# A change to a kernel

A Trainium2 kernel in raw Bass. Each change is traced through the code before it is run; then its result is given, and at the end why.

## The inputs

From the reference program:

~~~python
D_MODEL = 1024
BATCH = 1
SEQ = 1024
DEPTH = 1
SB_HEADS = 16
SB_HEAD_DIM = 64
SB_WIDTH = SB_HEADS * SB_HEAD_DIM
SB_BLOCK = 128
GLA_HEADS = 4
GLA_KEY_WIDTH = D_MODEL // 2
GLA_VALUE_WIDTH = D_MODEL
GLA_DK = GLA_KEY_WIDTH // GLA_HEADS
GLA_DV = GLA_VALUE_WIDTH // GLA_HEADS
GLA_GATE_RANK = 16
GLA_GATE_TAU = 16.0
GLA_CHUNK = 64
D_FF = -(-8 * D_MODEL // (3 * 256)) * 256
RMS_EPS = 1e-6
IN_SIZES = (SB_WIDTH, SB_WIDTH, SB_WIDTH,
            GLA_KEY_WIDTH, GLA_KEY_WIDTH, GLA_VALUE_WIDTH, GLA_VALUE_WIDTH, GLA_GATE_RANK,
            D_MODEL, D_MODEL)
IN_WIDTH = sum(IN_SIZES)
kernel_name = "hybrid_stickbreak_gla_gated_block"
_drawn_inputs = setup_inputs
def setup_inputs(seed: int = 0) -> dict:
    key = jax.random.key(seed)
    ks = jax.random.split(key, 16)
    f32 = jnp.float32
    nrm = lambda k, shape, fan_in: jax.random.normal(k, shape, f32) * (fan_in ** -0.5)
    gain = lambda k, shape: 1.0 + 0.02 * jax.random.normal(k, shape, f32)
    return {
        "x": jax.random.normal(ks[0], (BATCH, SEQ, D_MODEL), f32),
        "norm1_g": gain(ks[1], (DEPTH, D_MODEL)),
        "w_in": nrm(ks[2], (DEPTH, D_MODEL, IN_WIDTH), D_MODEL),
        "sb_q_norm_g": gain(ks[3], (DEPTH, SB_HEAD_DIM)),
        "sb_k_norm_g": gain(ks[4], (DEPTH, SB_HEAD_DIM)),
        "gla_gate_w2": nrm(ks[5], (DEPTH, GLA_GATE_RANK, GLA_KEY_WIDTH), GLA_GATE_RANK),
        "gla_gate_b": 0.1 * jax.random.normal(ks[6], (DEPTH, GLA_KEY_WIDTH), f32),
        "gla_out_norm_g": gain(ks[7], (DEPTH, GLA_DV)),
        "w_branch_sb": nrm(ks[8], (DEPTH, SB_WIDTH, D_MODEL), SB_WIDTH),
        "w_branch_gla": nrm(ks[9], (DEPTH, GLA_VALUE_WIDTH, D_MODEL), GLA_VALUE_WIDTH),
        "w_out": nrm(ks[10], (DEPTH, D_MODEL, D_MODEL), D_MODEL),
        "norm2_g": gain(ks[11], (DEPTH, D_MODEL)),
        "w_ffn_gate": nrm(ks[12], (DEPTH, D_MODEL, D_FF), D_MODEL),
        "w_ffn_up": nrm(ks[13], (DEPTH, D_MODEL, D_FF), D_MODEL),
        "w_ffn_down": nrm(ks[14], (DEPTH, D_FF, D_MODEL), D_FF),
    }
def setup_inputs(seed=0):
    import zlib
    import numpy as np
    out = dict(_drawn_inputs(seed))
    spreads = {}
    factors = {'norm1_g': 3.243,
     'sb_q_norm_g': 22.578,
     'sb_k_norm_g': 29.11,
     'gla_gate_b': 3.792,
     'gla_out_norm_g': 8.0,
     'norm2_g': 11.349}
    for name, (base, spread) in spreads.items():
        noise = np.random.default_rng([zlib.crc32(name.encode()), seed]).standard_normal(out[name].shape)
        drawn = base * np.exp(spread * noise) if base else spread * noise
        out[name] = __import__('jax').numpy.asarray(drawn.astype(out[name].dtype))
    for name, factor in factors.items():
        out[name] = (out[name] * factor).astype(out[name].dtype)
    return out
~~~

## The kernel

This version passes the check below. Parts that the changes do not touch are left out, as marked.

~~~python
from contextlib import ExitStack
import numpy as np
import concourse.bass as bass
from concourse import mybir
F32 = mybir.dt.float32
F32R = mybir.dt.float32r
I32 = mybir.dt.int32
BF16 = mybir.dt.bfloat16
ALU = mybir.AluOpType
ACT = mybir.ActivationFunctionType
AX_X = mybir.AxisListType.X
ds = bass.ds
P = 128
S = 1024
D = 1024
KT = D // P
TT = S // P
HALF = 512
NH = S // HALF
EPS = 1e-6
# ... lines 21 to 23 left out
LR = 16
LR_LOW = 32
LR_COLS = 48
TAU = 16.0
FF = 2816
SBQ, SBK, SBV = 0, 1024, 2048
GLQ, GLK, GLV, GLR, GLLR = 3072, 3584, 4096, 5120, 6144
GATE = 6160
def need(eng, sem, value):
    if isinstance(value, int) and value <= 0:
        return
    eng.wait_ge(sem, value)
class Chain:
    def __init__(self, eng, sem):
        self.eng, self.sem, self.base, self.n = eng, sem, 0, 0
    def enter(self, base):
        self.base, self.n = base, 0
    def link(self, ins):
        self.n += 1
        ins.then_inc(self.sem, 1)
        self.eng.wait_ge(self.sem, self.base + self.n)
# ... lines 45 to 48 left out
class Weights:
    def __init__(self, nc, ctx, name, ring):
        self.nc, self.ring, self.base = nc, ring, 0
        sb = lambda n, dt: ctx.enter_context(nc.sbuf_tensor(f"{name}_{n}", [P, ring, D], dt))
        sem = lambda n: ctx.enter_context(nc.semaphore(f"{name}_{n}"))
# ... lines 54 to 58 left out
    def prime_pool(self, pool):
        self.nc.gpsimd.memset(self.ones[:], 1.0).then_inc(self.rounded, 1)
        pool.wait_ge(self.rounded, 1)
        pool.sem_inc(self.ready, self.ring)
# ... lines 63 to 67 left out
    def load(self, sp, lot, step, src):
        s = step % self.ring
        need(sp, self.ready, self.base + lot + step + 1)
        dst = self.raw[:, s, :].rearrange("p (k c) -> p k c", k=src.shape[1])
        sp.dma_start(dst, src).then_inc(self.loaded[s], 16)
    def split(self, pool, lot, step, done=None):
        s = step % self.ring
        raw, hi, lo = self.raw[:, s, :], self.hi[:, s, :], self.lo[:, s, :]
        pool.wait_ge(self.loaded[s], ((self.base + lot) // self.ring + step // self.ring + 1) * 16)
        if done is not None:
            pool.wait_ge(*done)
        self.nc.gpsimd.tensor_tensor(hi[:, 0:64], raw[:, 0:64], self.ones[:], ALU.mult)
        self.nc.gpsimd.tensor_scalar(hi[:, 64:D], raw[:, 64:D], 1.0, 0.0, ALU.mult, ALU.add).then_inc(self.rounded, 1)
        pool.wait_ge(self.rounded, self.base + lot + step + 2)
        for at in (slice(0, D // 2), slice(D // 2, D)):
            ins = self.nc.gpsimd.tensor_tensor(lo[:, at], raw[:, at], hi[:, at], ALU.subtract)
        ins.then_inc(self.ready, 1)
# ... lines 85 to 88 left out
def weight_cols(w, col):
    return w.rearrange("(k p) c -> p k c", p=P)[:, :, ds(col, P)]
def project_part(nc, acc, wt, xt, half, part, parts):
    (w_hi, w_lo), (x_hi, x_lo) = wt, xt
    steps = [(a, b, k) for a, b in ((w_hi, x_hi), (w_hi, x_lo), (w_lo, x_hi)) for k in range(KT)]
    per = len(steps) // parts
    ins = None
    for n in range(part * per, (part + 1) * per):
        a, b, k = steps[n]
        ins = nc.tensor.matmul(acc, a[:, k, :], b[:, k, half * HALF:(half + 1) * HALF],
                               start=(n == 0), stop=(n == len(steps) - 1))
    return ins
def constants(nc, ctx):
    sb = lambda n, shape, dt: ctx.enter_context(nc.sbuf_tensor(n, shape, dt))
    c = {
        "ident": sb("ident", [P, P], F32), "ident_b": sb("ident_b", [P, P], BF16),
# ... lines 105 to 107 left out
CONSTANTS = 6
def make_constants(nc, pool, c, made):
    chain = Chain(pool, made)
    for name in ("ident", "ident_b", "not_before"):
        chain.link(nc.gpsimd.memset(c[name][:], 0.0))
        if name in ("ident", "ident_b"):
            chain.link(nc.gpsimd.affine_select(out=c[name][:], in_=c[name][:], compare_op=ALU.not_equal,
                                               fill=1.0, base=0, pattern=[[-1, P]], channel_multiplier=1))
    chain.link(nc.gpsimd.affine_select(out=c["not_before"][:], in_=c["not_before"][:],
                                       compare_op=ALU.is_gt, fill=-1e30, base=0, pattern=[[-1, P]],
                                       channel_multiplier=1))
    assert chain.n == CONSTANTS
def rsqrt_guess(nc, chain, ms, y):
    chain.link(nc.vector.tensor_scalar(y.bitcast(I32), ms.bitcast(I32), -0.5, 1597463007.0, ALU.mult, ALU.add))
    chain.link(nc.vector.tensor_scalar(ms, ms, -0.5, None, ALU.mult))
def rsqrt_newton(nc, chain, ms, y, u):
    chain.link(nc.vector.tensor_tensor(u, y, y, ALU.mult))
    chain.link(nc.vector.tensor_tensor(u, u, ms, ALU.mult))
    chain.link(nc.vector.scalar_tensor_tensor(y, u, 1.5, y, ALU.add, ALU.mult))
def rsqrt(nc, chain, ms, y, u):
# ... lines 128 to 232 stand in the diff
WEIGHT_STEPS = [(hh, g, j) for hh in range(2) for g in range(NH) for j in range(4 * g + 4)]
WEIGHT_SLOT = list(range(6, 10)) + list(range(11, 31))
NSC, NWT = len(SCORE_STEPS), len(WEIGHT_STEPS)
# ... lines 236 to 254 left out
def stick_breaking(nc, c, hT, w_in, qk_gains, osb_t, gates_t, W, following, ot, ot_out, ot_read, ogla_t, z0, y, y_in):
    with ExitStack() as ctx:
        sb = lambda n, shape, dt: ctx.enter_context(nc.sbuf_tensor(f"sb_{n}", shape, dt))
        ps = lambda n, shape: ctx.enter_context(nc.psum_tensor(f"sb_{n}", shape, F32))
        sem = lambda n: ctx.enter_context(nc.semaphore(f"sb_{n}"))
# ... lines 260 to 267 left out
        ms = sb("ms", [P, 2, TT * 2], F32)
# ... lines 269 to 273 left out
        steps = k_rs[:].rearrange("p t c -> p (t c)")
        ends = sb("ends", [SB_DH, 2, TT], F32)
        v = sb("v", [P, TT, 2, 2, SB_DH], F32R)
        rows = [sb(f"rows{g}", [P, 4, HALF * (g + 1)], F32) for g in range(NH)]
# ... lines 278 to 281 left out
        G = [ps(f"g{h}", [P, HALF]) for h in range(NH)]
        Z = [z0, ps("z1", [P, S])]
        T = ps("t", [P, HALF])
        O = ps("o", [P, HALF])
        g_loaded, gains_made = sem("g_loaded"), sem("gains_made")
        g_done = [sem(f"g_done{h}") for h in range(NH)]
        g_free = [sem(f"g_free{h}") for h in range(NH)]
# ... lines 289 to 300 left out
        t_done = sem("t_done")
# ... lines 302 to 309 left out
        dve_step = sem("dve_step")
# ... lines 311 to 326 left out
        with nc.Block() as block:
            @block.sync
            def _(sp):
# ... lines 330 to 393 left out
            def _(pool):
                W.split(pool, 0, 1)
                W.split(pool, 0, 2, (g_done[1], 1))
                W.split(pool, 0, 3, (g_done[1], 3))
                W.split(pool, 0, 4, (g_done[1], 6))
                def body(it, last):
                    if last:
                        splits = {0: (5, 0), LAST_FILL[7] + 2: (6, 1), LAST_FILL[15] + 2: (7, 2)}
                    else:
                        splits = {0: (5, 0), 10: (6, 1), 19: (7, 3), 25: (8, 6)}
                    for s in range(SLOTS):
                        if s in splits:
                            step, uses = splits[s]
                            W.split(pool, units(it), step, (g_done[1], g_uses(it) + uses))
                rounds(pool, PAIRS, body)
# ... lines 409 to 412 left out
                def fill(it_units, step, eighth, use):
                    half, part = eighth // 4, eighth % 4
                    if eighth == 0:
                        W.take(pe, it_units, step)
                    if part == 0:
                        pe.wait_ge(g_free[half], use + 1)
                    ins = project_part(nc, G[half][:], W.tile(step), hT, half, part, 4)
                    if part == 3:
                        ins.then_inc(g_done[half], 1)
# ... lines 422 to 438 left out
                        ins = nc.tensor.transpose(Z[1][:, j * P:(j + 1) * P], steps[:, j * P:(j + 1) * P], c["ident"][:])
# ... lines 440 to 542 left out
                def square(half, use):
                    act.wait_ge(g_done[half], use + 1)
                    nc.scalar.activation(sq[:, half, :], G[half][:], ACT.Square, scale=SB_DH ** -0.5).then_inc(sq_ready, 1)
# ... lines 546 to 635 left out
            def _(dve):
# ... lines 637 to 644 left out
                def copy_k(prep, half, use):
                    dve.wait_ge(sq_ready, 4 * prep + half + 1)
                    nc.vector.tensor_copy(k_new[:, half * HALF:(half + 1) * HALF], G[half][:]
                                          ).then_inc(g_free[half], 1)
# ... lines 649 to 687 left out
                def sum_o(it, e, g):
# ... lines 689 to 693 left out
                    for tb in range(4 * g, 4 * g + 4):
                        at = slice((tb - 4 * g) * P, (tb - 4 * g + 1) * P)
                        ins = nc.vector.scalar_tensor_tensor(ot[e * SB_DH:(e + 1) * SB_DH, tb * P:(tb + 1) * P],
# ... lines 697 to 791 left out
GLA_UNITS = 6
GLA_TILES = GLA_UNITS * (GLA_HEADS + 1)
GLA_TASKS = 9
GLA_T = CHUNKS + 8
GLA_CHAIN = 25
O_SLOT = (24, 26, 30, 31)
V_SLOT_GLA = (34, 35, 36, 37)
# ... lines 799 to 805 stand in the diff
        sem = lambda n: ctx.enter_context(nc.semaphore(f"gla_{n}"))
        lr_raw, lr_both = sb("lr_raw", [P, KT, LR]), sb("lr_both", [P, KT, LR_COLS], F32R)
        lr_st = sb("lr_st", [P, S], F32R)
        w2_raw, w2_st = [sb(n, [P, GLA_HEADS * GLA_DK], dt) for n, dt in (("w2_raw", F32), ("w2_st", F32R))]
        w2_h = sb("w2_h", [P, GLA_DK], F32R)
        gb_all, gb_h = sb("gb_all", [P, GLA_HEADS]), sb("gb_h", [P, 1])
        og = sb("og", [P, 2])
        mask = sb("mask", [P, LEVELS, P])
# ... lines 814 to 819 stand in the diff
        E = sb("e", [P, 2, S])
        decay = sb("decay", [P, 2, S])
        lr_t, lr_part = C[0:LR, :], decay[0:LR, 0, :]
        dec = sb("dec", [P, CHUNKS])
        vt = sb("vt", [P, 2, S])
        V = sb("v", [P, CHUNKS, GLA_DV])
        RT = sb("rt", [P, 2, S])
        masked = E[:, 0, :].rearrange("p (l i) -> p l i", l=LEVELS)
        sc = sb("sc", [P, 2, P])
        kt = sb("kt", [P, 2, P])
        state = sb("state", [P, GLA_DV])
# ... lines 831 to 841 stand in the diff
        cleared = sem("cleared")
        w2_split = sem("w2_split")
        lr_half, lr_high, lr_stacked = sem("lr_half"), sem("lr_high"), sem("lr_stacked")
        g_done = [sem(f"g_done{h}") for h in range(NH)]
        g_free = [sem(f"g_free{h}") for h in range(NH)]
# ... lines 847 to 855 left out
        t_done, t_free = sem("t_done"), sem("t_free")
        o_done, o_free = sem("o_done"), sem("o_free")
        ssq_ready = sem("ssq_ready")
# ... lines 859 to 862 left out
        dve_step = sem("dve_step")
# ... lines 864 to 868 left out
        N_LAST_GATES = 6
        def blocks(t, half):
            return t.rearrange("p (b a h) -> p b a h", a=2, h=half)
# ... lines 872 to 877 stand in the diff
                for n in range(4):
                    sp.dma_start(w2_raw[32 * n:32 * n + LR, :], w2).then_inc(small_loaded, 16)
                for dst, src in ((gb_all, gate_b), (og, out_gain)):
                    for n in range(dst.shape[1]):
                        sp.dma_start(dst[:, n:n + 1], src[:, n * P:(n + 1) * P].rearrange("a p -> p a")
                                     ).then_inc(small_loaded, 16)
                cols = [(GLQ, GLA_DK), (GLK, GLA_DK), (GLV, GLA_DV), (GLV + P, GLA_DV), (GLR, GLA_DV), (GLR + P, GLA_DV)]
# ... lines 885 to 887 left out
                def body(it, last):
                    for n, (col, width) in enumerate(cols):
                        src = GATE + (10 + n) * P if last else it * width + (col + width)
# ... lines 891 to 896 left out
                    if last:
                        for n in range(2):
                            W.load(sp, GLA_TILES, n, following[n])
                rounds(sp, GLA_HEADS, body)
                sp.wait_ge(o_out, 16 * 4 * GLA_HEADS)
                for half in range(NH):
# ... lines 903 to 911 stand in the diff
                chain.link(nc.gpsimd.memset(keep[:], 1.0))
                chain.link(nc.gpsimd.memset(keep[:].rearrange("p (c t) -> p c t", t=P)[:, :, 0:1], 0.0))
                for lv in range(LEVELS - 1):
                    half = 1 << lv
                    second = blocks(mask[:, lv, :], half)[:, :, 1, :]
                    chain.link(nc.gpsimd.memset(second, 1.0))
# ... lines 918 to 935 left out
            def _(pe):
                def fill(lot, step, eighth, use):
                    half, part = eighth // 4, eighth % 4
                    if eighth == 0:
                        W.take(pe, lot, step)
                    if part == 0:
                        pe.wait_ge(g_free[half], use + 1)
                    ins = project_part(nc, G[half][:], W.tile(step), hT, half, part, 4)
                    if part == 3:
                        ins.then_inc(g_done[half], 1)
                def transpose_v(n, use):
# ... lines 947 to 950 left out
                        ins = nc.tensor.transpose(T[:, q * P:(q + 1) * P], vt[:, d, j * P:(j + 1) * P], c["ident"][:])
                    ins.then_inc(t_done, 1)
                def logits(prep, use):
                    pe.wait_ge(w2_ready, prep + 1)
                    pe.wait_ge(s_free, use + 1)
                    flat = SC[:].rearrange("p l i -> p (l i)")
                    for half in range(NH):
                        at = slice(half * HALF, (half + 1) * HALF)
                        ins = nc.tensor.matmul(flat[:, at], w2_h[:], lr_st[:, at], start=True, stop=True)
                    ins.then_inc(s_done, 1)
                def next_logits(prep, half, use):
                    pe.wait_ge(w2_ready, prep + 1)
# ... lines 963 to 989 stand in the diff
                    at = slice(ch * P, (ch + 1) * P)
                    pe.wait_ge(t_free, t_uses(it) + ch)
                    nc.tensor.transpose(T[:, 0:P], k_out[:, at], c["ident"][:]).then_inc(t_done, 1)
                    pe.wait_ge(s_free, s_uses(it) + ch + 1)
                    for lv in range(LEVELS - 1):
                        nc.tensor.matmul(SC[:, lv, :], X[:, lv, at], X[:, lv, at], start=True, stop=True)
# ... lines 996 to 1040 left out
            def _(act):
# ... lines 1042 to 1051 left out
                def copy_v(n, use):
                    d, cg = n // 2, n % 2
                    act.wait_ge(t_done, use + 1)
                    nc.scalar.copy(V[:, 4 * cg:4 * cg + 4, d * P:(d + 1) * P],
                                   T[:].rearrange("p (j n) -> p j n", j=4)).then_inc(t_free, 1)
                def log_sigmoid(prep, use):
# ... lines 1058 to 1061 left out
                    nc.scalar.activation(e, e, ACT.Exp, scale=-1.0).then_inc(abs_ready, 1)
                    act.wait_ge(abs_ready, 2 * prep + 2)
                    nc.scalar.activation(e, e, ACT.Ln, bias=1.0).then_inc(log_ready, 1)
                def next_abs(prep, half, use):
                    act.wait_ge(g_done[half], use + 1)
                    nc.scalar.activation(decay[:, 0, half * HALF:(half + 1) * HALF], G[half][:], ACT.Abs, bias=gb_h[:]
                                         ).then_inc(abs_ready, 1)
                def next_exp(prep):
                    act.wait_ge(abs_ready, abs_uses(prep) + 2)
                    nc.scalar.activation(decay[:, 0, :], decay[:, 0, :], ACT.Exp, scale=-1.0).then_inc(abs_ready, 1)
# ... lines 1072 to 1074 left out
                def exponential(prep, task):
                    act.wait_ge(d_ready, GLA_TASKS * prep + task + 1)
                    e = E[:, task % 2, :]
                    if task == 0:
                        nc.scalar.activation(dec[:], C[:].rearrange("p (c t) -> p c t", t=P)[:, :, P - 1],
# ... lines 1080 to 1091 stand in the diff
                    nc.scalar.copy(lr_st[64:64 + LR, at], lr_t[:, at]).then_inc(lr_stacked, 1)
                log_sigmoid(0, 0)
                for task in range(GLA_TASKS):
# ... lines 1095 to 1106 left out
                def copy_kt(it, ch):
                    act.wait_ge(t_done, t_uses(it) + ch + 1)
                    nc.scalar.copy(kt[:, ch % 2, :], T[:, 0:P]).then_inc(t_free, 1)
                def copy_o(it, ch):
                    act.wait_ge(o_done, CHUNKS * it + ch + 1)
                    nc.scalar.copy(obuf[:, ch, :], O[ch % 2][:, 0:GLA_DV]).then_inc(o_free, 1)
                    act.wait_ge(o_free, CHUNKS * it + ch + 3)
                    act.wait_ge(ssq_ready, CHUNKS * it + ch + 1)
                    nc.scalar.activation(junk, obuf[:, ch, :], ACT.Square,
                                         accum_out=ssq[:, ch:ch + 1]).then_inc(ssq_ready, 1)
# ... lines 1117 to 1166 left out
                rounds(act, GLA_HEADS, body)
            @block.vector
            def _(dve):
# ... lines 1170 to 1175 stand in the diff
                nc.vector.tensor_tensor(lr_both[:, :, LR_LOW:LR_COLS], lr_raw[:], lr_both[:, :, 0:LR], ALU.subtract
                                        ).then_inc(lr_split, 1)
                nc.vector.tensor_copy(w2_st[:], w2_raw[:]).then_inc(w2_split, 1)
                dve.wait_ge(w2_split, 1)
                nc.vector.tensor_tensor(w2_st[64:P, :], w2_raw[64:P, :], w2_st[64:P, :], ALU.subtract).then_inc(w2_split, 1)
                dve.wait_ge(w2_split, 2)
                def stack_low_rank(half):
                    at = slice(half * HALF, (half + 1) * HALF)
                    dve.wait_ge(lr_half, half + 1)
                    nc.vector.tensor_tensor(lr_t[:, at], G[half][0:LR, :], lr_part[:, at], ALU.add).then_inc(g_free[half], 1)
                    dve.wait_ge(g_free[half], 3)
                    dve.wait_ge(lr_high, half + 1)
                    for row in (LR_LOW, 64 + LR_LOW):
                        nc.vector.tensor_tensor(lr_st[row:row + LR, at], lr_t[:, at], lr_st[0:LR, at], ALU.subtract
                                                ).then_inc(lr_stacked, 1)
                def copy_q(half, use):
                    dve.wait_ge(g_done[half], use + 1)
                    nc.vector.tensor_scalar(q_new[:, half * HALF:(half + 1) * HALF], G[half][:], GLA_DK ** -0.5,
                                            None, ALU.mult).then_inc(g_free[half], 1)
                def copy_k(half, use):
                    dve.wait_ge(g_done[half], use + 1)
                    nc.vector.tensor_copy(k_new[:, half * HALF:(half + 1) * HALF], G[half][:]
                                          ).then_inc(g_free[half], 1)
# ... lines 1199 to 1225 left out
                def exponents(prep, task):
# ... lines 1227 to 1238 left out
                    nc.vector.tensor_tensor(eb[:, :, 1, :], cb[:, :, 1, :], mid, ALU.subtract).then_inc(d_ready, 1)
                def factors(prep, task):
                    dve.wait_ge(e_ready, GLA_TASKS * prep + task + 1)
                    e = E[:, task % 2, :]
                    if task == 0:
                        ins = nc.vector.tensor_tensor(q_in[:], q_new[:], e, ALU.mult)
                    elif task == 1:
                        ins = nc.vector.tensor_tensor(k_out[:], k_new[:], e, ALU.mult)
                    else:
# ... lines 1248 to 1250 left out
                        ins = nc.vector.tensor_tensor(xb[:, :, 1, :], eb[:, :, 1, :], blocks(q_new[:], half)[:, :, 1, :],
# ... lines 1252 to 1255 left out
                    nc.vector.tensor_copy(k_diag[:], k_new[:])
                def gate_r(it, d):
                    dve.wait_ge(r_sig, 2 * it + d + 1)
# ... lines 1259 to 1270 stand in the diff
                diagonal()
                for task in range(GLA_TASKS):
                    if task + 1 < GLA_TASKS:
                        exponents(0, task + 1)
                    factors(0, task)
                first = chain.n
                def mask_scores(it, ch):
                    dve.wait_ge(s_done, s_uses(it) + ch + 1)
                    nc.vector.tensor_tensor(masked, SC[:], mask[:], ALU.mult).then_inc(s_free, 1)
# ... lines 1280 to 1288 left out
                def update(it, ch):
# ... lines 1290 to 1292 left out
                    else:
                        dve.wait_ge(st_free, (CHUNKS - 1) * it + ch + 1)
                        ins = nc.vector.scalar_tensor_tensor(state[:], state[:], dec[:, ch:ch + 1], ST[:, 0:GLA_DV],
                                                             ALU.mult, ALU.add)
                    ins.then_inc(st_free, 1)
                def root_o(it, cg):
                    dve.wait_ge(ssq_ready, CHUNKS * it + (4 * cg + 5))
                    at = slice(4 * cg, 4 * cg + 4)
                    ms, y, u = stat[:, 0, at], stat[:, 1, at], stat[:, 2, at]
# ... lines 1302 to 1364 left out
    at = t % (TT // 2)
# ... lines 1366 to 1370 left out
def merge_and_project(nc, o_t, osb_out, gates_t, weights, w_out, x, y, y_in, gla_parts, gla_acc, W, merged, ssq, next_gain, gain_in,
# ... lines 1372 to 1377 left out
    with ExitStack() as ctx:
        sb = lambda n, shape, dt=F32: ctx.enter_context(nc.sbuf_tensor(f"mp_{n}", shape, dt))
        sem = lambda n: ctx.enter_context(nc.semaphore(f"mp_{n}"))
# ... lines 1381 to 1384 left out
        ps = lambda n: ctx.enter_context(nc.psum_tensor(f"mp_{n}", [P, HALF], F32))
# ... lines 1386 to 1389 left out
        hi_done, lo_done = sem("hi_done"), sem("lo_done")
        x_loaded = sem("x_loaded")
# ... lines 1392 to 1398 left out
        dve_step = sem("dve_step")
        weighted = sem("weighted")
        scaled = sem("scaled")
# ... lines 1402 to 1444 left out
            def _(pool):
                def step(i, u, last):
                    j = 2 * i + u
                    for n, done in enumerate((base(j) - NH * SB_STEP, base(j), base(j) + NH)):
                        W.split(pool, 6 * i, 2 + 3 * u + n, (pe_done, done))
                    if last:
                        W.split(pool, 6 * i, 5 + 3 * u, (pe_done, base(j) + 2 * NH))
                        pool.wait_ge(gain_in, 16)
                        for t in range(POOL_WEIGHTED):
                            pool.wait_ge(out_free, tile_done(t))
                            rows, gain, dst = by_quarter(y[:, t, :]), by_quarter(gain_all[:]), xg_tile(xg, t)
                            for x in range(2):
                                ins = nc.gpsimd.tensor_tensor(dst[:, x], rows[:, x], gain[:, x], ALU.mult)
                            ins.then_inc(weighted, 1)
                steps(pool, lambda: None, step)
# ... lines 1460 to 1473 left out
                def square(t):
                    act.wait_ge(out_free, 4 + OUTS * (LAST - 1) + NH * (t + 1))
                    act.wait_ge(*((sq_done, t) if t else (m_split, NH * KT)))
                    nc.scalar.activation(merged[:], y[:, t, :], ACT.Square, accum_out=ssq[:, t:t + 1]).then_inc(sq_done, 1)
                def scale(t):
                    act.wait_ge(dve_step, ROOT_CHAIN)
                    act.wait_ge(weighted, t + 1)
                    nc.scalar.activation(xg_tile(xg, t), xg_tile(xg, t), ACT.Copy, scale=roots[:, TT + t:TT + t + 1]
                                         ).then_inc(scaled, 1)
# ... lines 1483 to 1625 left out
def norm_and_feed_forward(nc, c, ssq, y, g_all, xg, work, raw_g, raw_in, w_gate, w_up, w_down, out):
# ... lines 1627 to 1638 left out
    G, U = 0, 1
    with ExitStack() as ctx:
        sb = lambda n, shape, dt=F32, stack=ctx: stack.enter_context(nc.sbuf_tensor(f"ff_{n}", shape, dt))
        sem = lambda n: ctx.enter_context(nc.semaphore(f"ff_{n}"))
# ... lines 1643 to 1668 left out
        dve_step = sem("dve_step")
# ... lines 1670 to 1699 left out
        first = lambda chunk: SLOTS_PER * chunk
        d_first = lambda chunk: SLOTS_PER * chunk + NP
        ring = lambda n: (NP + n) % RING
        with nc.Block() as block:
# ... lines 1704 to 1729 left out
                def low(slot, m, p, count):
                    pool.wait_ge(w_high, count)
                    nc.gpsimd.tensor_tensor(w_lo[slot][:], operand(m, p), w_hi[slot][:], ALU.subtract
                                            ).then_inc(w_ready, 1)
# ... lines 1734 to 1800 left out
                def scale(tile):
                    root = work[:, TT + tile:TT + tile + 1]
                    nc.scalar.activation(xg_tile(xg, tile), xg_tile(xg, tile), ACT.Copy, scale=root).then_inc(rows_scaled, 1)
# ... lines 1804 to 1821 left out
                def high(slot, n, ch):
                    m, p = n % 2, ORDER[n // 2]
                    if p == P1 or p == P2 or p == P4:
                        act.wait_ge(raw_loaded[m], 16 * ch + 16)
                    else:
                        act.wait_ge(s_made, 8 * ch + {P3: 7 + m, P5: 2 * m + 2, P6: 5 + m, P7: 2 * m + 1}[p])
                    nc.scalar.copy(w_hi[slot][:], operand(m, p)).then_inc(w_high, 1)
# ... lines 1829 to 1900 left out
            def _(dve):
# ... lines 1902 to 1996 left out
                ms, root, u_tmp = [work[:, n * TT:(n + 1) * TT][:, late] for n in range(3)]
# ... lines 1998 to 2013 left out
            def _(pe):
                def flip(bank, tile, x):
                    for q in range(KH):
                        ins = nc.tensor.transpose(tr[bank][:, q, :], xg_tile(xg, tile)[:, x, q, :], c["ident"][:])
# ... lines 2018 to 2037 left out
                def gate_up(ch, slot, at, norm=False):
                    for n, p in enumerate(ORDER):
                        for m in (G, U):
# ... lines 2041 to 2049 left out
                            bank = {P1: X, P2: A, P3: E, P5: Y, P6: X, P7: X, P4: X}[p][m]
# ... lines 2051 to 2063 left out
                def down_block(ch):
                    for n, (nh, t) in enumerate(D_GROUPS):
# ... lines 2066 to 2072 left out
                        rows = slice(t % 4 * P, (t % 4 + 1) * P)
# ... lines 2074 to 2089 left out
def layer(nc, x, norm1_g, w_in, sb_q_norm_g, sb_k_norm_g, gla_gate_w2, gla_gate_b, gla_out_norm_g,
          w_branch_sb, w_branch_gla, w_out, norm2_g, w_ffn_gate, w_ffn_up, w_ffn_down, out):
    scratch = lambda n, rows: nc.dram_tensor(n, [rows, S], F32, kind="Internal").ap()
    osb_t, ogla_t = scratch("osb_t", D), scratch("ogla_t", D)
    gates_t = scratch("gates_t", 2 * D)
    with ExitStack() as ctx:
        sb = lambda stack, n, shape, dt=F32: stack.enter_context(nc.sbuf_tensor(n, shape, dt))
        c = constants(nc, ctx)
        ssq = sb(ctx, "ssq", [P, TT])
        roots = sb(ctx, "roots", [P, 64])
        raw_in = ctx.enter_context(nc.semaphore("raw_in"))
        gain_in = ctx.enter_context(nc.semaphore("gain_in"))
# ... lines 2102 to 2104 left out
        with ExitStack() as branches:
            W = Weights(nc, branches, "w", 2)
            g_all = sb(branches, "g_all", [P, D])
            ot = g_all
            ot_out = branches.enter_context(nc.semaphore("sb_ot_out"))
            ot_read = branches.enter_context(nc.semaphore("gla_ot_read"))
            with ExitStack() as heads:
# ... lines 2112 to 2123 stand in the diff
                y_in = branches.enter_context(nc.semaphore("y_in"))
                stick_breaking(nc, c, hT, w_in[0], (sb_q_norm_g, sb_k_norm_g), osb_t, gates_t, W,
                               [weight_cols(w, 0) for w in branch_weights[::-1]], ot, ot_out, ot_read,
                               ogla_t, z0, y, y_in)
                W.next_phase(SB_TILES)
                sb(heads, "y_place", [P, TT, D])
                with ExitStack() as place:
                    sb(place, "below_xg", [P, KT // 2, S])
                    xg = sb(place, "xg", [P, 2, 2, KT // 2, HALF])
# ... lines 2133 to 2149 left out
~~~

## The check

Each version is built for the chip and then run in the instruction-level simulator with its race detector on. The run must end, and the outputs must be finite and agree with the reference within bounds. A version can fail by a data race, a semaphore race, a deadlock, NaN or inf, wrong values, a read of memory that it has not written, or a refusal by the build. The simulator fills memory that was never written with NaN and refuses most reads of bytes that still belong to an earlier tile. The race detector takes semaphore waits and drains, with what follows from them, as order. Queue order serves between TensorE's matmuls and transposes, except in the row-tile case below; on another engine it does not order a compute instruction's write after an earlier compute instruction's read, whatever the distance. It also counts as data races, when nothing orders them, two engines on one PSUM bank and 32-partition quadrant, reads included; two matmuls from different row tiles of one tiling mode into one bank and quadrant; and two Pool instructions in which different Q7 cores both read or both write the same 16 partitions, the cores being counted from each operand's start partition. A wait on an engine's compute instruction covers its earlier compute instructions. Most reads of SBUF or PSUM bytes last written under another tensor's name are refused, padding included.

## Change 1, to the kernel above

~~~diff
--- before.py
+++ after.py
@@ -128,105 +128,6 @@
     rsqrt_guess(nc, chain, ms, y)
     for _ in range(3):
         rsqrt_newton(nc, chain, ms, y, u)
-def norm_transposed(nc, c, name, src, x, g_all, ssq, gain, hT, W, following):
-    h_hi, h_lo = hT
-    groups = [range(2), range(2, 5), range(5, TT)]
-    ahead = 3
-    BANKS = 8
-    with ExitStack() as ctx:
-        sb = lambda n, shape, dt=F32: ctx.enter_context(nc.sbuf_tensor(f"{name}_{n}", shape, dt))
-        sem = lambda n: ctx.enter_context(nc.semaphore(f"{name}_{n}"))
-        xg = sb("xg", [P, TT, D])
-        junk = sb("junk", [P, 2, D])
-        work = sb("work", [P, 3, TT])
-        bank = [ctx.enter_context(nc.psum_tensor(f"{name}_t{i}", [P, 4, P], F32)) for i in range(BANKS)]
-        x_loaded = [sem(f"x_loaded{i}") for i in range(TT)]
-        g_loaded = sem("g_loaded")
-        ssq_ready = sem("ssq_ready")
-        xg_ready = sem("xg_ready")
-        dve_step = sem("dve_step")
-        t_done = sem("t_done")
-        hi_done = sem("hi_done")
-        lo_done = sem("lo_done")
-        const_made = sem("const_made")
-        def block_of(t, i, half):
-            return t[:, 4 * half:4 * half + 4, i * P:(i + 1) * P]
-        with nc.Block() as block:
-            @block.sync
-            def _(sp):
-                for i in range(TT):
-                    sp.dma_start(x[:, i, :], src[i * P:(i + 1) * P, :]).then_inc(x_loaded[i], 16)
-                    if i == 1:
-                        sp.dma_start(g_all[:], gain[0].partition_broadcast(P)).then_inc(g_loaded, 16)
-                for n, w in enumerate(following):
-                    W.load(sp, 0, n, w)
-            @block.scalar
-            def _(act):
-                def square(i):
-                    act.wait_ge(x_loaded[i], 16)
-                    if i > 1:
-                        act.wait_ge(ssq_ready, i - 1)
-                    nc.scalar.activation(junk[:, i % 2, :], x[:, i, :], ACT.Square,
-                                         accum_out=ssq[:, i:i + 1]).then_inc(ssq_ready, 1)
-                def high(i):
-                    for half in range(2):
-                        act.wait_ge(t_done, 2 * i + half + 1)
-                        nc.scalar.copy(block_of(h_hi, i, half), bank[(2 * i + half) % BANKS][:]).then_inc(hi_done, 1)
-                for i in range(5):
-                    square(i)
-                high(0)
-                square(5)
-                high(1)
-                square(6)
-                square(7)
-                for i in range(2, TT):
-                    high(i)
-            @block.gpsimd
-            def _(pool):
-                make_constants(nc, pool, c, const_made)
-                W.prime_pool(pool)
-                pool.wait_ge(xg_ready, TT)
-                W.split(pool, 0, 0)
-            @block.vector
-            def _(dve):
-                chain = Chain(dve, dve_step)
-                dve.sem_inc(lo_done, BANKS)
-                def root(tiles):
-                    at = slice(tiles[0], tiles[-1] + 1)
-                    dve.wait_ge(ssq_ready, tiles[-1] + 1)
-                    ms, y, u = work[:, 0, at], work[:, 1, at], work[:, 2, at]
-                    chain.link(nc.vector.tensor_scalar(ms, ssq[:, at], 1.0 / D, EPS, ALU.mult, ALU.add))
-                    rsqrt(nc, chain, ms, y, u)
-                def scale(i):
-                    if i == 0:
-                        dve.wait_ge(g_loaded, 16)
-                    nc.vector.scalar_tensor_tensor(xg[:, i, :], x[:, i, :], work[:, 1, i:i + 1], g_all[:],
-                                                   ALU.mult, ALU.mult).then_inc(xg_ready, 1)
-                def low(i):
-                    for half in range(2):
-                        dve.wait_ge(hi_done, 2 * i + half + 1)
-                        nc.vector.tensor_tensor(block_of(h_lo, i, half), bank[(2 * i + half) % BANKS][:],
-                                                block_of(h_hi, i, half), ALU.subtract).then_inc(lo_done, 1)
-                for i in range(TT + ahead):
-                    for tiles in groups:
-                        if i == tiles[0]:
-                            root(tiles)
-                    if i < TT:
-                        scale(i)
-                    if i >= ahead:
-                        low(i - ahead)
-            @block.tensor
-            def _(pe):
-                pe.wait_ge(const_made, CONSTANTS)
-                for i in range(TT):
-                    pe.wait_ge(xg_ready, i + 1)
-                    for half in range(2):
-                        u = (2 * i + half) % BANKS
-                        pe.wait_ge(lo_done, 2 * i + half + 1)
-                        for q in range(4):
-                            k = 4 * half + q
-                            ins = nc.tensor.transpose(bank[u][:, q, :], xg[:, i, k * P:(k + 1) * P], c["ident"][:])
-                        ins.then_inc(t_done, 1)
 SLOTS = 32
 SCORE_SLOT = [0, 1, 2, 3, 4, 5, 6, 7, 9, 11, 12, 13, 14, 15, 16, 17]
 SCORE_STEPS = [(hh, tb) for hh in range(2) for tb in range(TT)]
@@ -799,7 +700,11 @@
 LOGIT_SLOT = (6, 9)
 EXP_SLOT = (26, 30, 32, 35, 37, 38, 40, 41, 43)
 N_MADE = 3 + 3 * (LEVELS - 1) + 1
-def linear_attention(nc, c, hT, w_in, w2, gate_b, out_gain, ogla_t, gates_t, W, following, tail, tail_out):
+def norm_and_linear_attention(nc, c, hT, x, x_ssq, x_gain, w_in, w2, gate_b, out_gain, ogla_t, gates_t, W, first_tiles,
+                              following, tail, tail_out):
+    h_hi, h_lo = hT
+    GROUPS = NH * KT
+    ROW_HALF = TT // NH
     with ExitStack() as ctx:
         sb = lambda n, shape, dt=F32: ctx.enter_context(nc.sbuf_tensor(f"gla_{n}", shape, dt))
         ps = lambda n, shape: ctx.enter_context(nc.psum_tensor(f"gla_{n}", shape, F32))
@@ -814,6 +719,8 @@
         keep = sb("keep", [P, S], BF16)
         q_new, k_new = sb("q_new", [P, S]), sb("k_new", [P, S])
         q_diag, k_diag = sb("q_diag", [P, S]), sb("k_diag", [P, S])
+        with ExitStack() as place:
+            rows = place.enter_context(nc.sbuf_tensor("norm1_rows", [P, TT, D], F32))
         X = sb("x", [P, LEVELS - 1, S])
         q_in, k_out = sb("q_in", [P, S]), sb("k_out", [P, S])
         C = sb("c", [P, S])
@@ -831,11 +738,22 @@
         obuf = sb("obuf", [P, CHUNKS, GLA_DV])
         junk = E[:, 1, 0:GLA_DV]
         ssq, stat = sb("ssq", [P, CHUNKS]), sb("stat", [P, 3, CHUNKS])
+        x_work, x_g = sb("x_work", [P, 3, TT]), sb("x_g", [P, KT])
+        g_rows = sb("g_rows", [KT, P])
+        x_junk = obuf[:].rearrange("p (i c) d -> p i (c d)", i=2)
         G = [ps(f"g{h}", [P, HALF]) for h in range(NH)]
         SC = ps("s", [P, LEVELS, P])
         O = [ps(f"o{b}", [P, HALF]) for b in range(2)]
         ST = ps("st", [P, HALF])
         T = ps("t", [P, HALF])
+        flat_sc = SC[:].rearrange("p l i -> p (l i)")
+        turn = [O[0][:], O[1][:], ST[:], T[:], flat_sc[:, 0:HALF], flat_sc[:, HALF:S]]
+        x_loaded = [sem(f"x_loaded{i}") for i in range(TT)]
+        x_gain_in, x_gain_turned, x_gain_ready = sem("x_gain_in"), sem("x_gain_turned"), sem("x_gain_ready")
+        squared, scaled = sem("squared"), sem("scaled")
+        turned, h_high, h_split = sem("turned"), sem("h_high"), sem("h_split")
+        x_step = sem("x_step")
+        const_made = sem("const_made")
         small_loaded = sem("small_loaded")
         made = sem("made")
         lr_split = sem("lr_split")
@@ -872,6 +790,16 @@
         with nc.Block() as block:
             @block.sync
             def _(sp):
+                def load_row(i):
+                    sp.dma_start(rows[:, i, :], x[i * P:(i + 1) * P, :]).then_inc(x_loaded[i], 16)
+                load_row(0)
+                sp.dma_start(g_rows[:], x_gain[0].rearrange("(k p) -> k p", p=P)).then_inc(x_gain_in, 16)
+                for i in range(1, ROW_HALF):
+                    load_row(i)
+                W.load(sp, 0, 0, first_tiles[0])
+                for i in range(ROW_HALF, TT):
+                    load_row(i)
+                W.load(sp, 0, 1, first_tiles[1])
                 sp.dma_start(lr_raw[:], w_in.rearrange("(k p) c -> p k c", p=P)[:, :, GLLR:GLLR + LR]
                              ).then_inc(small_loaded, 16)
                 sp.wait_ge(cleared, 1)
@@ -903,9 +831,12 @@
                     sp.wait_ge(gate_out[half], 16 * (N_LAST_GATES - 1))
             @block.gpsimd
             def _(pool):
+                make_constants(nc, pool, c, const_made)
+                W.prime_pool(pool)
                 nc.gpsimd.memset(w2_raw[:], 0.0).then_inc(cleared, 1)
                 nc.gpsimd.memset(lr_st[:].bitcast(F32), 0.0).then_inc(cleared, 1)
                 nc.gpsimd.memset(lr_both[:, :, LR:LR_LOW].bitcast(F32), 0.0).then_inc(cleared, 1)
+                W.split(pool, 0, 0, (scaled, ROW_HALF))
                 W.split(pool, 0, 1)
                 chain = Chain(pool, made)
                 chain.link(nc.gpsimd.memset(mask[:], 0.0))
@@ -963,27 +894,49 @@
                     pe.wait_ge(g_free[half], use + 1)
                     at = slice(half * HALF, (half + 1) * HALF)
                     nc.tensor.matmul(G[half][:], w2_h[:], lr_st[:, at], start=True, stop=True).then_inc(g_done[half], 1)
-                def low_rank():
+                def turn_rows(half):
+                    pe.wait_ge(scaled, ROW_HALF * (half + 1))
+                    for k in range(KT):
+                        n = KT * half + k
+                        need(pe, h_split, n - len(turn) + 1)
+                        for i in range(ROW_HALF):
+                            ins = nc.tensor.transpose(turn[n % len(turn)][:, i * P:(i + 1) * P],
+                                                      rows[:, ROW_HALF * half + i, k * P:(k + 1) * P], c["ident"][:])
+                        ins.then_inc(turned, 1)
+                def low_rank(half):
                     pe.wait_ge(cleared, 3)
                     pe.wait_ge(lr_split, 2)
-                    for half in range(NH):
-                        pe.wait_ge(g_free[half], 2)
-                        steps = [(part, k) for part in hT for k in range(KT)]
-                        for n, (part, k) in enumerate(steps):
-                            ins = nc.tensor.matmul(G[half][0:LR_COLS, :], lr_both[:, k, :],
-                                                   part[:, k, half * HALF:(half + 1) * HALF],
-                                                   start=(n == 0), stop=(n == len(steps) - 1))
-                        ins.then_inc(g_done[half], 1)
-                for n in range(GLA_UNITS):
+                    pe.wait_ge(g_free[half], 2)
+                    steps = [(part, k) for part in hT for k in range(KT)]
+                    for n, (part, k) in enumerate(steps):
+                        ins = nc.tensor.matmul(G[half][0:LR_COLS, :], lr_both[:, k, :],
+                                               part[:, k, half * HALF:(half + 1) * HALF],
+                                               start=(n == 0), stop=(n == len(steps) - 1))
+                    ins.then_inc(g_done[half], 1)
+                def fill_half(n, half):
+                    for eighth in range(4 * half, 4 * half + 4):
+                        fill(0, n, eighth, n + (n > 0))
+                pe.wait_ge(const_made, CONSTANTS)
+                pe.wait_ge(x_gain_in, 16)
+                nc.tensor.transpose(turn[-1][:, 0:KT], g_rows[:], c["ident"][0:KT, 0:KT]).then_inc(x_gain_turned, 1)
+                pe.wait_ge(x_gain_ready, 1)
+                turn_rows(0)
+                pe.wait_ge(h_split, KT)
+                fill_half(0, 0)
+                turn_rows(1)
+                low_rank(0)
+                pe.wait_ge(h_split, GROUPS)
+                fill_half(0, 1)
+                fill_half(1, 0)
+                low_rank(1)
+                fill_half(1, 1)
+                pe.wait_ge(lr_stacked, 3 * NH)
+                logits(0, 0)
+                for n in range(2, GLA_UNITS):
                     for eighth in range(8):
-                        fill(0, n, eighth, n + (n > 0))
+                        fill(0, n, eighth, n + 1)
                         if n == 5 and eighth % 2 == 0:
                             transpose_v(eighth // 2, eighth // 2)
-                    if n == 0:
-                        low_rank()
-                    if n == 1:
-                        pe.wait_ge(lr_stacked, 3 * NH)
-                        logits(0, 0)
                 def scores(it, ch):
                     if ch == 0:
                         pe.wait_ge(f_ready, GLA_TASKS * (it + 1))
@@ -1080,12 +1033,26 @@
                                              ACT.Exp, scale=1.0 / TAU)
                     nc.scalar.activation(e, C[:] if task == 0 else e, ACT.Exp,
                                          scale=1.0 / TAU).then_inc(e_ready, 1)
+                def square(i):
+                    act.wait_ge(x_loaded[i], 16)
+                    need(act, squared, i - 1)
+                    nc.scalar.activation(x_junk[:, i % 2, :], rows[:, i, :], ACT.Square,
+                                         accum_out=x_ssq[:, i:i + 1]).then_inc(squared, 1)
+                def high(n):
+                    half, k = n // KT, n % KT
+                    act.wait_ge(turned, n + 1)
+                    nc.scalar.activation(h_hi[:, k, half * HALF:(half + 1) * HALF], turn[n % len(turn)], ACT.Copy,
+                                         scale=x_g[:, k:k + 1]).then_inc(h_high, 1)
+                for i in range(TT):
+                    square(i)
+                act.wait_ge(x_gain_ready, 1)
+                for n in range(GROUPS):
+                    high(n)
+                act.wait_ge(cleared, 2)
                 for half in range(NH):
                     act.wait_ge(g_done[half], 2)
                     nc.scalar.copy(lr_part[:, half * HALF:(half + 1) * HALF], G[half][LR_LOW:LR_LOW + LR, :]
                                    ).then_inc(lr_half, 1)
-                act.wait_ge(cleared, 2)
-                for half in range(NH):
                     at = slice(half * HALF, (half + 1) * HALF)
                     act.wait_ge(g_free[half], 3)
                     nc.scalar.copy(lr_st[0:LR, at], lr_t[:, at]).then_inc(lr_high, 1)
@@ -1170,6 +1137,33 @@
                 chain = Chain(dve, dve_step)
                 for sem_ in (g_free[0], g_free[1], s_free, st_free):
                     dve.sem_inc(sem_, 1)
+                x_chain = Chain(dve, x_step)
+                def root(half):
+                    at = slice(ROW_HALF * half, ROW_HALF * (half + 1))
+                    dve.wait_ge(squared, ROW_HALF * (half + 1))
+                    ms, y, u = x_work[:, 0, at], x_work[:, 1, at], x_work[:, 2, at]
+                    x_chain.link(nc.vector.tensor_scalar(ms, x_ssq[:, at], 1.0 / D, EPS, ALU.mult, ALU.add))
+                    rsqrt(nc, x_chain, ms, y, u)
+                def scale(i):
+                    nc.vector.tensor_scalar(rows[:, i, :], rows[:, i, :], x_work[:, 1, i:i + 1], None, ALU.mult
+                                            ).then_inc(scaled, 1)
+                def low(n):
+                    half, k = n // KT, n % KT
+                    at = slice(half * HALF, (half + 1) * HALF)
+                    dve.wait_ge(h_high, n + 1)
+                    if n == 0:
+                        dve.wait_ge(x_gain_ready, 1)
+                    nc.vector.scalar_tensor_tensor(h_lo[:, k, at], turn[n % len(turn)], x_g[:, k:k + 1], h_hi[:, k, at],
+                                                   ALU.mult, ALU.subtract).then_inc(h_split, 1)
+                dve.wait_ge(x_gain_turned, 1)
+                nc.vector.tensor_copy(x_g[:], turn[-1][:, 0:KT]).then_inc(x_gain_ready, 1)
+                for half in range(NH):
+                    root(half)
+                    for i in range(ROW_HALF * half, ROW_HALF * (half + 1)):
+                        scale(i)
+                    if half == 0:
+                        for n in range(KT):
+                            low(n)
                 dve.wait_ge(small_loaded, 16 * (5 + GLA_HEADS + 2))
                 nc.vector.tensor_copy(lr_both[:, :, 0:LR], lr_raw[:]).then_inc(lr_split, 1)
                 dve.wait_ge(lr_split, 1)
@@ -1259,12 +1253,14 @@
                     nc.vector.scalar_tensor_tensor(RT[:, d, :], RT[:, d, :], og[:, d:d + 1], vt[:, d, :], ALU.mult,
                                                    ALU.mult).then_inc(r_ready, 1)
                 head_gate(0)
-                for half in range(NH):
-                    copy_q(half, 0)
-                for half in range(NH):
-                    stack_low_rank(half)
-                for half in range(NH):
-                    copy_k(half, 2)
+                copy_q(0, 0)
+                for n in range(KT, GROUPS):
+                    low(n)
+                stack_low_rank(0)
+                copy_q(1, 0)
+                copy_k(0, 2)
+                stack_low_rank(1)
+                copy_k(1, 2)
                 dve.wait_ge(made, N_MADE)
                 chain.enter(0)
                 cumulate(0, 0)
@@ -2112,12 +2108,9 @@
                 hT = [sb(heads, f"h1_{n}", [P, KT, S], F32R) for n in ("hi", "lo")]
                 with ExitStack() as place:
                     y = sb(place, "y", [P, TT, D])
-                with ExitStack() as first:
-                    x_sb = sb(first, "x_sb", [P, TT, D])
-                    norm_transposed(nc, c, "norm1", x[0], x_sb, g_all, ssq, norm1_g, hT, W,
-                                    [weight_cols(w_in[0], col) for col in (GLQ, GLK)])
-                linear_attention(nc, c, hT, w_in[0], gla_gate_w2[0], gla_gate_b, gla_out_norm_g, ogla_t, gates_t, W,
-                                 [weight_cols(w_in[0], col) for col in (SBK, SBQ)], ot, ot_read)
+                norm_and_linear_attention(nc, c, hT, x[0], ssq, norm1_g, w_in[0], gla_gate_w2[0], gla_gate_b, gla_out_norm_g,
+                                          ogla_t, gates_t, W, [weight_cols(w_in[0], col) for col in (GLQ, GLK)],
+                                          [weight_cols(w_in[0], col) for col in (SBK, SBQ)], ot, ot_read)
                 W.next_phase(GLA_TILES)
                 branch_weights = w_branch_sb[0], w_branch_gla[0]
                 z0 = heads.enter_context(nc.psum_tensor("z0", [P, S], F32))
~~~

### Trace

1. Hunks in order.
 - `norm_transposed` is removed, with its block, eight banks and semaphores.
 - `linear_attention` becomes `norm_and_linear_attention`, with `GROUPS` = 16 and `ROW_HALF` = 4.
 - `rows` [P, 8, 1024] F32 is placed and released just before `X`.
 - New small tensors are `x_work`, `x_g` and `g_rows`; `x_junk` is a view of `obuf`; `turn` is six banks over O, ST, T and SC; 18 semaphores are added.
 - SP loads rows, the gain and weight tiles 0 and 1.
 - Pool makes the constants, primes W, clears, then splits tile 0 after `(scaled, ROW_HALF)`.
 - PE gets `turn_rows`, a per-half `low_rank` and half fills.
 - ACT gets `square` and `high`, and its low-rank copies merge into one loop.
 - DVE gets `root`, `scale`, `low` and a new order of the G consumers.
 - The call site drops `x_sb`.

2. Overlay. `flat_sc[:, HALF:S]` needs LEVELS*128 = 1024, so LEVELS = 8. `X` is 7*4096 = 28672 bytes and `q_in` is 4096, 32768 together, exactly the size of `rows`. `k_out`, `C`, `E` and `decay` lie beyond it. Can X be written while rows are still read? The DVE writes X and q_in in `factors`, behind `e_ready`, which follows the logits. PE issues `logits(0, 0)` after both `turn_rows`, and its matmuls complete in program order, so the printed writers are ordered. Pool lines 918 to 935 are left out. `rows` is read only after its own DMA, under its own name.

3. Space. Growth is 96 + 32 + 512 = 640 bytes. The visible tensors before the change sum to roughly 222.7 kB: hT 65536, W about 24.8 k, X 28672 and the rest. Adding 640 gives about 223.3 kB against 229376 active. Some allocations are unseen, so the exact total cannot be formed. The old sum already passed and the growth is small. PSUM is G 2 + SC 2 + O 2 + ST 1 + T 1 = 8 banks, unchanged.

4. Gain. `g_rows` is [8, 128] and its DMA adds 16 to `x_gain_in`. PE waits for that and for `const_made`, then transposes with an 8x8 identity into `turn[-1][:, 0:8]`, shape [128, 8]. DVE waits `x_gain_turned` and copies to `x_g`. PE waits `x_gain_ready` before any turn, so the first reuse of bank 5 (n = 5) is ordered. ACT waits it before `high`. The operands are legal: PE writes PSUM, and DVE reads it.

5. SP and Pool start. `prime_pool` raises `ready` to 2. Load 0 needs 1 and load 1 needs 2. SP then loads lr_raw and waits `cleared` 1. Pool clears before it waits on `scaled` 4, so no cycle arises there. `small_loaded` reaches 16*(1+4+4+2) = 176, equal to 16*(5+4+2).

6. Squares. For i = 0 and 1 `need` returns at once. For i = 2 it waits `squared` 1, so slot 0 is free; for i = 7 it waits 6, so square(5) is complete. `x_junk` views 8*256 elements as [2, 1024], which fits. The later `copy_o` is ACT writing the same bytes. `high(8)` waits turned 9, which follows scaled 8, which follows squared 8, so all eight squares are complete well before it.

7. Roots and scales. `root(0)` waits squared 4 and `root(1)` waits 8. `x_chain` has its own semaphore `x_step` and its count simply continues through the second root. The last Newton link waits for y before `scale` reads `x_work[:, 1, i:i+1]`, which matters because the Trainium skill's VectorE page says the DRAIN does not make a scalar operand safe. `scale(i)` writes rows in place with identical start addresses, so the two-port half-and-half order reads each element before its own write. ACT's read of each row is covered by `squared`.

8. Turn ring. For n = 0 to 5 no wait is made. For n = 6 PE waits h_split 1, so low(0) has read bank 0; low(0) waited h_high 1, so ACT's read is done too. For n = 8 it needs 3; for n = 15 it needs 10, so low(9) is done, and it used 9 % 6 = 3, as does 15 % 6. ACT and DVE never share a bank at once: low(n) waits h_high n+1, and other banks carry later n. No PSUM collision appears.

9. Values. Transpose i of group n reads `rows[:, 4*half+i, k*P:...]` into columns i*128, and `high` writes h_hi at k, half*512. That is the transposed layout. h_hi is the rounded turn*g, and h_lo is turn*g minus h_hi, with one PSUM input in the DVE instruction. `ACT.Copy` with a pointer scale matches the meaning in the skill's ScalarE page.

10. Does the split DVE order deadlock? PE does turn_rows(0), then h_split 8, then `fill_half(0, 0)` with g_free[0] at 1, giving g_done[0] = 1. DVE has finished low(0..7), root(1), scales, lr_both and w2 work, then head_gate(0), whose body is left out, then `copy_q(0, 0)`, giving g_free[0] = 2. It then does low(8..15). PE in `turn_rows(1)` stalls at n = 14 for h_split 9, which is low(8); that needs turned 9, already issued. So both move.

11. `low_rank(0)` needs cleared 3, lr_split 2 and g_free[0] 2, all met. It reads the first-half columns, covered by h_split 8. g_done[0] = 2, and ACT, after high(15), copies lr_part and raises lr_half to 1. DVE adds, making g_free[0] = 3; ACT waits 3 and writes lr_st, then DVE subtracts after lr_high 1. The `cleared` 2 wait stands before these ACT copies, so the memset of lr_st is ordered.

12. PE then waits h_split 16 and does `fill_half(0, 1)`: g_done[1] = 1. DVE `copy_q(1, 0)` makes g_free[1] = 2. `fill_half(1, 0)` has use 2 and needs g_free[0] 3, met; g_done[0] = 3 and copy_k(0, 2) follows. `low_rank(1)` needs g_free[1] 2; g_done[1] = 2; ACT half 1; stack makes 3. `fill_half(1, 1)` needs 3, gives g_done[1] = 3, and copy_k(1, 2) makes 4. `lr_stacked` totals 3 per half, 6, as PE waits. At n = 2, use 3 needs g_free 4, met.

13. W reuse. Would a later split overwrite tile 0 or 1 early? Tile 0's last read is the fill behind g_done[1] = 1 and tile 1's is behind g_done[1] = 3, the same values the old order gave, since low_rank(1) still supplies the 2. `W.take` runs only at eighth 0, once per tile, in order.

14. Later use of the turn banks. `logits(0, 0)` writes SC after PE has waited h_split 16, so every ACT and DVE read of the six banks is complete, despite s_free and t_free being pre-credited. ST and O come later still. The DVE operands in `stack_low_rank` with two SBUF inputs both start in quadrant 0, so the quadrant hang does not apply.

15. Removed waits. Constants used later sit behind this block's end, and PE's own use is behind `const_made`. `g_all` is no longer loaded here; it serves as `ot`, and the new code reads the gain through `x_g` only. The 18 semaphores replace those of a phase that no longer exists; the exact total is unseen.

16. Weighing. No printed line gives a race, cycle, wrong index or unwritten read. The riskiest new access is `rows` under X and q_in; it is closed by program order on PE before `logits(0, 0)` and the chain to `factors`. The remaining doubt lies in unseen head_gate, Pool lines and the space margin. The forecast is a pass.

Verdict before the run: it passes the check (chance of passing: 85 in 100).

### Result

The version passed the check. It also gave the right result on a Trainium2 chip.

## Why change 1 passed

A near version deadlocked:

~~~text
DeadlockException: Deadlock detected!
simulate(): machine quiescent with 50 timeline(s) still parked — deadlock:
  core 0 I-2080: parked on SemWait { wait: SyncWait { sync_type: semaphore, id: 135, ant_name: Some("gla_g_done1"), wait_mode: sem_ge_imm, wait_value: Some(2), wait_reg: None }, receive_overhead_ns: 8 }
  core 0 I-2582: parked on SemWait { wait: SyncWait { sync_type: semaphore, id: 132, ant_name: Some("gla_lr_high"), wait_mode: sem_ge_imm, wait_value: Some(1), wait_reg: None }, receive_overhead_ns: 7 }
[cut]
~~~

From that version to this one:

~~~diff
--- before.py
+++ after.py
@@ -1049,10 +1049,9 @@
                 for n in range(GROUPS):
                     high(n)
+                act.wait_ge(cleared, 2)
                 for half in range(NH):
                     act.wait_ge(g_done[half], 2)
                     nc.scalar.copy(lr_part[:, half * HALF:(half + 1) * HALF], G[half][LR_LOW:LR_LOW + LR, :]
                                    ).then_inc(lr_half, 1)
-                act.wait_ge(cleared, 2)
-                for half in range(NH):
                     at = slice(half * HALF, (half + 1) * HALF)
                     act.wait_ge(g_free[half], 3)
~~~

The new DVE order most easily breaks at the low-rank stacking. `stack_low_rank(0)` waits `lr_high` 1 before `copy_q(1, 0)` raises `g_free[1]` to 2, and PE's `low_rank(1)` needs that 2 to bring `g_done[1]` to 2. ACT must therefore finish half 0's high copy before it asks for half 1. The single loop does so: after `act.wait_ge(g_done[half], 2)` and the `lr_part` copy it reaches `nc.scalar.copy(lr_st[0:LR, at], lr_t[:, at]).then_inc(lr_high, 1)` for half 0. `act.wait_ge(cleared, 2)` stands ahead of the loop and still orders the memset of `lr_st`.

The near version had two loops. ACT waited for `g_done[1]` to reach 2 before any `lr_high` increment. The message shows both printed ends: I-2080 parked on `gla_g_done1` at 2, likely ACT, and I-2582 parked on `gla_lr_high` at 1, likely DVE in `stack_low_rank(0)`. PE's wait on `g_free[1]` closes the cycle by the code; its line is not in the printed part of the message. The deciding rule comes from the code: each engine takes its waits in program order. The two-loop form suited the old DVE order, where both `copy_q` calls came before any stacking.

The trace in hindsight. The forecast was right. Steps 11 and 12 decide it: they carry half 0 through `lr_half`, `g_free[0]` 3 and `lr_high` 1 before "DVE `copy_q(1, 0)` makes g_free[1] = 2", though they never ask what the merged ACT loop prevents. One detail is false: step 14 calls `t_free` pre-credited, but the printed DVE loop credits `g_free[0]`, `g_free[1]`, `s_free` and `st_free`, and PE's waits on `t_free` add no one for a credit; its conclusion still holds through `h_split` 16. Step 10 passed over the unseen body of `head_gate`, step 2 over unseen Pool lines, step 3 over an incomplete space total, and step 13 over unseen split counts; the pass settles these for the checker. Step 3 compares with 229376 active bytes, while the Trainium skill's SBUF page puts about 208 KiB as usable; its rough total exceeds that, yet the version built and also gave the right result on the chip.

To carry over. When a change interleaves one engine's work per half, walk every partner engine's loops too, and check that none waits for a half 1 count that itself depends on an increment that half 0 still needs before it gives that increment.
